# A change to a kernel

A Trainium2 kernel in Tile. Each change is traced through the code before it is run; then its result is given, and at the end why.

## The inputs

From the reference program:

~~~python
D_MODEL = 1024
BATCH = 1
SEQ = 512
DEPTH = 2
D_FF = 2816
NORM_EPS = 1e-6
FFN_RES_WEIGHT = 0.5
D_CONV = D_MODEL
CONV_WIDTH = 31
CONV_LN_EPS = 1e-5
MLA_HEADS = 8
Q_LORA = 512
KV_LORA = 256
QK_NOPE = 128
QK_ROPE = 64
V_HEAD = 128
ROPE_THETA = 10000.0
Q_BLOCK = 128
IN_COLS = 2 * D_CONV + Q_LORA + KV_LORA + QK_ROPE
OUT_COLS = D_CONV + MLA_HEADS * V_HEAD
RWKV_HEAD = 64
RWKV_HEADS = D_MODEL // RWKV_HEAD
DECAY_LORA = 64
AAA_LORA = 64
GATE_LORA = 128
RWKV_GN_EPS = 64e-5
N_SHIFT_MIX = 6
kernel_name = 'hybrid_conv_mla_rwkv7_macaron'
~~~

The reference program's inputs, by name, type and shape:

~~~text
x: float32 [1, 512, 1024]
positions: int32 [1, 512]
ffn_norm: float32 [2, 2, 1024]
ffn_w_gate: float32 [2, 2, 1024, 2816]
ffn_w_up: float32 [2, 2, 1024, 2816]
ffn_w_down: float32 [2, 2, 2816, 1024]
mix_norm_even: float32 [1, 1024]
w_in: float32 [1, 1024, 2880]
conv_w: float32 [1, 31, 1024]
conv_b: float32 [1, 1024]
conv_ln_g: float32 [1, 1024]
conv_ln_b: float32 [1, 1024]
q_norm: float32 [1, 512]
w_uq: float32 [1, 512, 1536]
kv_norm: float32 [1, 256]
w_ukv: float32 [1, 256, 2048]
w_out: float32 [1, 2048, 1024]
mix_norm_odd: float32 [1, 1024]
time_mu: float32 [1, 6, 1024]
w_r: float32 [1, 1024, 1024]
w_k: float32 [1, 1024, 1024]
w_v: float32 [1, 1024, 1024]
w_o: float32 [1, 1024, 1024]
w0: float32 [1, 1024]
w1: float32 [1, 1024, 64]
w2: float32 [1, 64, 1024]
a0: float32 [1, 1024]
a1: float32 [1, 1024, 64]
a2: float32 [1, 64, 1024]
g1: float32 [1, 1024, 128]
g2: float32 [1, 128, 1024]
k_k: float32 [1, 1024]
k_a: float32 [1, 1024]
r_k: float32 [1, 16, 64]
ln_x_g: float32 [1, 1024]
ln_x_b: float32 [1, 1024]
final_norm: float32 [1024]
~~~

## The kernel

This version passes the check below. Parts that the changes do not touch are left out, as marked.

~~~python
from contextlib import ExitStack, contextmanager
from itertools import zip_longest
import numpy as np
import concourse.bass as bass
import concourse.tile as tile
from concourse import mybir
from concourse.masks import make_identity
F32 = mybir.dt.float32
F32R = mybir.dt.float32r
I32 = mybir.dt.int32
AF = mybir.ActivationFunctionType
ALU = mybir.AluOpType
AX = mybir.AxisListType
P = 128
T = 512
# ... lines 16 to 20 left out
C = 64
NC = T // C
RAW, UNIT = 8, 4
DVE_CONV = 2
# ... lines 25 to 33 left out
ROWS = slice(0, 64), slice(64, P)
class Weights:
    def __init__(self, k, src, nblocks, name):
        self.k, self.src, self.n, self.name = k, src, nblocks, name
        self.q = self.loaded = 0
        self.raws, self.raw, self.hi, self.lo, self.home = [], None, None, None, k.wpool
    def load(self):
        k, q = self.k, self.loaded
        u, c, m = q // 16, q % 16, min(RAW, self.n - q)
        raw = k.wpool.tile([P, RAW * P], F32, tag="raw", name=f"{self.name}r{q}", bufs=k.nraw)
        k.nc.sync.dma_start(out=raw[:, : m * P], in_=self.src[u, :, c * P : (c + m) * P])
        self.raws.append(raw)
        self.loaded += m
    def next(self, n=1):
        k, nc, q = self.k, self.k.nc, self.q
        if q % RAW == 0:
            if self.loaded == q:
                self.load()
            self.raw = self.raws.pop(0)
        if q % UNIT == 0:
# ... lines 54 to 58 left out
            else:
                self.hi, self.lo = (k.tile(self.name + p, "xs", F32R) for p in "hl")
            nc.scalar.copy(out=self.hi[:, : m * P], in_=part)
            nc.vector.tensor_sub(self.lo[:, : m * P], part, self.hi[:, : m * P].bitcast(F32))
        self.q += n
        s = slice((q % UNIT) * P, (q % UNIT + n) * P)
        return self.hi[:, s], self.lo[:, s]
class Trunk:
    def __init__(self, tc, ctx, vecs):
# ... lines 68 to 70 left out
        self.dram = ctx.enter_context(tc.tile_pool(name="scratch", bufs=1, space=bass.MemoryType.DRAM))
# ... lines 72 to 78 left out
        nc.scalar.activation(out=self.mhalf, in_=self.ones[:, 0:8], func=AF.Copy, scale=-0.5)
        self.rest_mu = self.cpool.tile([P, 6 * KD], F32, name="rest_mu")
        nc.vector.tensor_scalar(out=self.rest_mu, in0=self.col("time_mu", 0, 6 * KD), scalar1=-1.0, scalar2=1.0, op0=ALU.mult, op1=ALU.add)
        self.x = [self.cpool.tile([P, T], F32, name=f"x{f}") for f in range(KD)]
# ... lines 83 to 85 left out
        self.xpool = ctx.enter_context(tc.tile_pool(name="operands", bufs=1))
    @contextmanager
    def phase(self, name, bufs, banks):
        self.bufs = bufs
        with self.tc.tile_pool(name=name, bufs=1, reuse_waits="tile") as self.apool:
# ... lines 91 to 93 left out
    def psum_banks(self, name, banks):
        self.banks = banks
        with self.tc.tile_pool(name=name + "_ps", bufs=1, space=bass.MemoryType.PSUM, reuse_waits="tile") as self.ps:
            yield
    def tile(self, name, tag="t", dt=F32, n=T):
        self.n += 1
        if tag == "xs":
            return self.xpool.tile([P, n], dt, tag=tag, name=f"{name}_{self.n}", bufs=16)
        return self.apool.tile([P, n], dt, tag=tag, name=f"{name}_{self.n}", bufs=self.bufs[tag])
# ... lines 103 to 105 left out
    def psum(self, name, tag="ps"):
        self.n += 1
        return self.ps.tile([P, T], F32, tag=tag, name=f"{name}_{self.n}", bufs=self.banks[tag])
    def col(self, name, k=0, n=1):
        part, c, _ = COLS[name]
        return self.vec[part][:, c + k : c + k + n]
# ... lines 112 to 122 left out
    def split(self, src, name, tag):
        hi, lo = self.tile(name + "h", tag, F32R), self.tile(name + "l", tag, F32R)
        self.nc.scalar.copy(out=hi, in_=src)
        self.nc.vector.tensor_sub(lo, src, hi.bitcast(F32))
        return hi, lo
    def sum_squares(self, tiles, tag="t"):
        nc = self.nc
        sqs = []
        for x in tiles:
# ... lines 132 to 135 left out
            sqs.append(sq)
        return sqs
    def token_mean(self, addends, count, tag="pt", eps=0.0):
        nc = self.nc
        ps = self.psum("tf", tag)
        for i, a in enumerate(addends):
# ... lines 142 to 156 left out
        ps = self.psum("bc", bank)
        nc.tensor.matmul(ps, lhsT=self.ones, rhs=dg, start=True, stop=True)
        return ps
    def await_norm(self, gain):
        self.n += 1
        self.gain, self.xs = gain, []
        self.squares = [self.cpool.tile([P, T], F32, tag="r", name=f"r{self.n}", bufs=2)]
    def finished(self, f):
        nc = self.nc
        g = self.col(self.gain, f)
        sq = self.tile("sq") if f else self.squares[0]
        self.xs.append((self.tile("xh", "xs", F32R), self.tile("xl", "xs", F32R)))
        hi, lo = self.xs[-1]
        def operand():
            nc.scalar.activation(out=hi, in_=self.x[f], func=AF.Copy, scale=g)
# ... lines 172 to 193 left out
    def dense_group(self, n, w, xs, tag="ps", between=None):
        out = [self.psum("grp", tag) for _ in range(n)]
        for k, x in enumerate(xs):
            for ps in out:
                self.product(ps, w.next(), x, k == 0, k == len(xs) - 1)
# ... lines 199 to 202 left out
    def ffn_body(self, name, gu, w_down, coming, gain, out, beside):
        nc = self.nc
        xs, beside = self.xs, iter(beside)
        dn = Weights(self, w_down, NJ * KD, name + "dn")
        first = self.dense_group(2 * FIRST, gu, xs, between=self.norm)
        r, rcol = self.squares[0], self.rcol
        hs, xt = [], []
        for j in range(NJ):
            if j < FIRST:
                ps = first[2 * j : 2 * j + 2]
            else:
                ps = [self.psum("g"), self.psum("u")]
                for p in ps:
                    self.dense(p, gu, xs)
# ... lines 217 to 222 left out
            hs.append(self.split(h, "h", "h"))
            if not coming and 0 <= j - FIRST < 8:
                xt.append(self.turned(*divmod(j - FIRST, 2)))
# ... lines 226 to 236 left out
    def rope_tables(self, pos):
# ... lines 238 to 243 left out
        nc.vector.tensor_scalar_mul(a, a, self.col("inv_freq"))
# ... lines 245 to 253 left out
        nc.scalar.activation(out=self.sin, in_=a, func=AF.Sin, scale=self.col("sign"))
        nc.scalar.activation(out=self.cos, in_=c, func=AF.Sin, scale=-1.0, bias=self.col("half_pi"))
    def rope(self, src, out):
        nc = self.nc
        sw, t = self.tile("sw"), self.tile("rt")
        nc.scalar.copy(out=sw[0:64, :], in_=src[64:128, :])
        nc.scalar.copy(out=sw[64:128, :], in_=src[0:64, :])
        nc.vector.tensor_mul(t, src, self.cos)
        nc.vector.tensor_mul(sw, sw, self.sin)
        nc.vector.tensor_add(out, t, sw)
    def latent(self, zs, gain, r, rcol):
# ... lines 265 to 274 left out
        for k, z in enumerate(zs):
            nc.vector.scalar_tensor_tensor(out=z, in0=z, scalar=self.col(gain, k), in1=rho, op0=ALU.mult, op1=ALU.mult)
            out.append(self.split(z, "lat", "a"))
        return out
    def dense(self, out, w, xs):
        for i, x in enumerate(xs):
            self.product(out, w.next(), x, i == 0, i == len(xs) - 1)
    def mixer(self, pos, *args):
        with self.phase("mixer", {"a": 16, "cx": 9, "cy": KD, "cv": KD + 1, "hp": 2, "p": 8, "t": 5, "ln": 3, "s1": 12}, {"ps": 3, "sc": 2, "pt": 2, "wo": 1}):
            self.load_vectors(self.apool, "mixer")
            self.rope_tables(pos)
            self.hd = self.dram.tile([KD - DVE_CONV, P, 2, T // 2 + 3], F32, name="hd")
            self.causal_mask()
            self.mixer_body(*args)
    def causal_mask(self):
        nc = self.nc
        self.mask = self.apool.tile([P, T], F32, tag="mask", name="mask", bufs=1)
        nc.gpsimd.memset(self.mask, 0.0)
        nc.gpsimd.affine_select(out=self.mask[:, T - P :], in_=self.mask[:, T - P :], pattern=[[-1, P]],
                                compare_op=ALU.is_ge, fill=-1e30, base=0, channel_multiplier=1)
    def shifted(self, c, pa, t):
        h = self.tile("hp", "hp", n=T + 6).rearrange("p (f u) -> p f u", f=2)
# ... lines 297 to 300 left out
    def conv_direct(self, c, h):
        nc = self.nc
        a, out = self.tile("ca", "cy"), self.tile("cv", "cv")
        nc.vector.tensor_scalar(out=a, in0=h, scalar1=self.col("conv_w", 31 * c + 30), scalar2=self.col("conv_d", c), op0=ALU.mult, op1=ALU.add)
        for s in range(1, 31):
            nc.vector.scalar_tensor_tensor(out=a[:, s:], in0=h[:, : T - s], scalar=self.col("conv_w", 31 * c + 30 - s), in1=a[:, s:],
                                           op0=ALU.mult, op1=ALU.add)
        nc.scalar.copy(out=out.rearrange("p (f u) -> p f u", f=2), in_=a.rearrange("p (u f) -> p f u", f=2))
        return out
    def conv_taps(self, c):
        nc = self.nc
        n, row = T // 2, T // 2 + 3
        ps, e = self.psum("cv", "pt"), self.tile("ce", "p")
        out = self.tile("cv", "cv")
        for half in range(2):
            part = slice(n * half, n * half + n)
            d = self.tile("cd", "cx")
            shape = [P, 16, 16, 2]
            nc.vector.tensor_mul(d.rearrange("p (m i f) -> p m i f", i=16, f=2),
                                 self.col("conv_t", 64 * (c - DVE_CONV) + 32 * half, 32).rearrange("p (m f) -> p m f", f=2).unsqueeze(2).to_broadcast(shape),
                                 self.col("diag", 0, 16).unsqueeze(1).unsqueeze(3).to_broadcast(shape))
            xs = []
            for i in range(4):
                if i % 2 == 0:
                    x = self.tile("cx", "cx")
                xs.append(x[:, n * (i % 2) : n * (i % 2) + n])
                src = self.hd[c - DVE_CONV, 64 * half + 16 * i : 64 * half + 16 * i + 16]
                nc.sync.dma_start(out=xs[i], in_=bass.AP(src.tensor, src.offset, [[row, 32], [1, 4], [1, n]]))
            for m in range(4):
                for i in range(4):
                    nc.tensor.matmul(ps[32 * i : 32 * i + 32, n * half + 4 * m : n * half + n], lhsT=d[:, 128 * i + 32 * m : 128 * i + 32 * m + 32],
                                     rhs=xs[i][:, : n - 4 * m], start=m == 0, stop=m == 3, skip_group_check=True)
            nc.scalar.activation(out=e[:, part], in_=ps[:, part], func=AF.Identity, bias=self.col("conv_b", 2 * c + half))
            nc.sync.dma_start(out=out[ROWS[half]], in_=e[:, part])
        return out
    def mixer_body(self, w_in, w_uq, w_uk, w_uv, w_out_attn, w_out_conv, coming):
        nc = self.nc
        scale = (128 + 64) ** -0.5
        xs = self.xs
        w = Weights(self, w_in, 23 * KD, "win")
        first = self.dense_group(3, w, xs, between=self.norm)
        r, rcol = self.squares[0], self.rcol
        cs, z = [], []
        def gated(c):
            ps = []
            for tag in ("ps", "sc"):
                ps.append(first.pop(0) if first else self.psum("cag", tag))
                if c > 1 or c == 1 and tag == "sc":
                    self.dense(ps[-1], w, xs)
            t = self.tile("gl")
            nc.vector.tensor_mul(t, ps[1], r)
            nc.scalar.activation(out=t, in_=t, func=AF.Tanh, scale=0.5)
# ... lines 353 to 355 left out
        for c in range(DVE_CONV):
            pa, t = gated(c)
            hc.append(self.tile("hc", "cy"))
            nc.vector.scalar_tensor_tensor(out=hc[c], in0=pa, scalar=0.5, in1=t, op0=ALU.mult, op1=ALU.mult)
        for i in range(6):
            ps = self.psum("lat")
            self.dense(ps, w, xs)
            z.append(self.tile("z", "cv"))
            nc.scalar.copy(out=z[i], in_=ps)
        ps = self.psum("kpe")
        self.dense(ps, w, xs)
# ... lines 367 to 370 left out
        for par in range(2):
            kpe.append(self.tile("kpe", "a"))
            nc.vector.tensor_scalar_mul(kpe[par], kr, self.col("parity", par))
        xq = self.latent(z[:4], "q_norm", r, rcol)
        xkv = self.latent(z[4:], "kv_norm", r, rcol)
        for c in range(DVE_CONV, KD):
            self.shifted(c, *gated(c))
            if c > DVE_CONV:
                cs.append(self.conv_taps(c - 1))
        cs.append(self.conv_taps(KD - 1))
# ... lines 381 to 384 left out
        for g in range(2):
            wb = [wv.next(4) for _ in range(2)]
            for b in range(4):
# ... lines 388 to 395 left out
                nc.scalar.copy(out=v[b][g], in_=ps)
        wq, wk = Weights(self, w_uq, 12 * 4, "wuq"), Weights(self, w_uk, 16, "wuk")
        def queries(h):
# ... lines 399 to 407 left out
            qn, kn = self.tile("qn", "xs"), self.tile("kn", "xs")
            nc.scalar.copy(out=qn, in_=psq)
            nc.scalar.copy(out=kn, in_=psk)
            return qn, kn, qpe
        def scores(h, qn, kn, qpe):
            out = []
            for i in range(4):
                n, q = (i + 1) * P, slice(i * P, (i + 1) * P)
# ... lines 416 to 420 left out
                nc.vector.tensor_tensor_reduce(out=p[:, :n], in0=ps[:, :n], in1=self.mask[:, T - n :], scale=-scale,
                                               scalar=3e38, op0=ALU.add, op1=ALU.min, accum_out=low)
                nc.scalar.activation(out=p[:, :n], in_=p[:, :n], func=AF.Exp, scale=-1.0, bias=low, accum_out=den)
                nc.vector.reciprocal(den, den)
                nc.vector.tensor_scalar_mul(p[:, :n], p[:, :n], den)
                out.append(p)
            return out
        def values(h, probs):
            po = self.psum("o")
            for i, p in enumerate(probs):
                n, q = (i + 1) * P, slice(i * P, (i + 1) * P)
# ... lines 432 to 435 left out
                nc.scalar.copy(out=pT[:, :n], in_=pt[:, :n])
# ... lines 437 to 439 left out
            return self.split(po, "o", "xs")
# ... lines 441 to 443 left out
        for h in range(8):
# ... lines 445 to 447 left out
            os.append(values(h, probs))
# ... lines 449 to 456 left out
    def close(self, w, xs, groups, tag, old=None):
        f = 0
        for n in groups:
            for ps in self.dense_group(n, w, xs, tag):
# ... lines 461 to 463 left out
    def conv_out(self, cs, w_out):
# ... lines 465 to 471 left out
            nc.vector.tensor_sub(a, a, mu)
        rs = self.spread_psum(self.inv_root(self.token_mean(self.sum_squares(cs, "ln"), D, "wo", 1e-5)), "ln", "wo")
        ys = []
        for c, a in enumerate(cs):
            nc.vector.scalar_tensor_tensor(out=a, in0=a, scalar=self.col("conv_ln_g", c), in1=rs, op0=ALU.mult, op1=ALU.mult)
            y, hi, lo = self.tile("cy", "hp", n=T + 6)[:, :T], self.tile("cyh", "cv", F32R), self.tile("cyl", "cy", F32R)
            nc.scalar.activation(out=y.rearrange("p (u f) -> p f u", f=2), in_=a.rearrange("p (f u) -> p f u", f=2), func=AF.Silu,
                                 bias=self.col("conv_ln_b", c))
            nc.vector.tensor_copy(hi, y)
            nc.vector.tensor_sub(lo, y, hi.bitcast(F32))
            ys.append((hi, lo))
        yield
        wo = Weights(self, w_out, KD * KD, "woc")
        for f in range(KD):
            ps = self.psum("wo", "wo")
            self.dense(ps, wo, ys)
            nc.vector.tensor_add(self.x[f], self.x[f], ps)
            yield
    def time_mix(self, src, coming):
        bufs = {"t": 13, "s": 6, "mx": 2, "q": 4, "so0": 2, "so1": 2, "m": 3, "hidh": 1, "hidl": 1}
        with self.phase("rwkv", bufs, {"ps": 2, "xy": 4, "pt": 2}):
            self.load_vectors(self.apool, "rwkv")
            self.recur(*self.time_mix_inputs(src), coming)
    def keep(self, name, dt=F32, n=T):
        return self.apool.tile([P, n], dt, tag=name, name=name, bufs=1)
    def time_mix_inputs(self, src):
        nc = self.nc
        def derived(name, src, mul, add):
            out = self.keep(name, n=src.shape[1])
            nc.vector.tensor_scalar(out=out, in0=src, scalar1=mul, scalar2=add, op0=ALU.mult, op1=ALU.add)
            return out
        self.half_w0 = derived("half_w0", self.col("w0", 0, KD), 0.5, 0.0)
        self.half_a0 = derived("half_a0", self.col("a0", 0, KD), 0.5, 0.0)
        self.half_ka = derived("half_ka", self.col("k_a", 0, KD), 0.5, 0.0)
        self.rest_ka = derived("rest_ka", self.col("k_a", 0, KD), -0.5, 1.0)
        self.neg_kk = derived("neg_kk", self.col("k_k", 0, KD), -1.0, 0.0)
        self.resets = self.apool.tile([P, T], F32, tag="resets", name="resets", bufs=1)
        nc.gpsimd.memset(self.resets, 1.0)
        nc.gpsimd.memset(self.resets[:, ::C], 0.0)
        self.zero = self.keep("zero", n=2)
        nc.gpsimd.memset(self.zero, 0.0)
# ... lines 513 to 522 stand in the diff
        hid, hg = self.lora_hidden(src["w_lora1"])
        xn = self.x
        w = {n: Weights(self, src[n], m, n) for n, m in
             (("w_r", 64), ("w_k", 64), ("w_v", 64), ("w_o", 64), ("w_g2", 8))}
        high = self.tc.high_priority
        self.yall = self.early_tile("ys", F32).rearrange("p (f t) -> p f t", f=KD)
        self.ys = [self.yall[:, f] for f in range(KD)]
        uv = self.keep("uv", n=KD * 2 * T).rearrange("p (f t) -> p f t", f=KD)
        self.pb, self.uv = uv, uv.rearrange("p f (c j v) -> p f c j v", c=NC, j=2)
        k, r, v = (self.project(xn, m, w[n], PROJ_GROUPS[n]) for m, n in ((2, "w_k"), (0, "w_r"), (3, "w_v")))
        raw, *wa = (self.tile("wa", "q", dt, n=KD * P) for dt in (F32, F32R, F32R))
# ... lines 534 to 540 stand in the diff
                vectors.append(self.decays(f, [t[:, f * P : (f + 1) * P] for t in wa], hid))
                if f:
                    self.chunk_vectors(f - 1, *vectors[f - 1])
        with high():
            self.chunk_vectors(7, *vectors[7])
        for f in range(KD):
            ps = next(r)
            with high():
                self.readout(f, self.receptance(f, ps, self.tile("ro", "s")))
            if f in (0, 4):
                self.solve(f // 4)
        for f in range(KD):
            ps = next(v)
            with high():
                self.values(f, ps)
                if f in (3, 5):
                    self.merge(f // 5)
        return hg, w, spill
    def gates(self, hg, w):
        nc = self.nc
        self.gate = []
# ... lines 562 to 570 stand in the diff
        old = []
        for k in range(KD):
            old.append(self.tile("xo"))
            self.nc.sync.dma_start(out=old[k], in_=spill[k])
        gated = gated + [self.split(self.ys[f], "yo", "xs") for f in range(4, KD)]
        self.await_norm(*coming)
        self.close(w, gated, RWKV_GROUPS, "xy", old)
    def split_early(self, f):
        return self.split_late(f, self.tile("yoh", "xs", F32R), self.tile("yol", "xs", F32R), slice(0, T - P))
    def split_late(self, f, hi, lo, ts=slice(T - P, T)):
        self.nc.scalar.copy(out=hi[:, ts], in_=self.ys[f][:, ts])
        self.nc.vector.tensor_sub(lo[:, ts], self.ys[f][:, ts], hi[:, ts].bitcast(F32))
        return hi, lo
    def project(self, xn, m, w, groups):
        xs = []
        for n in groups:
            out = [self.psum("pr", "xy") for _ in range(n)]
            for k in range(KD):
                if len(xs) <= k:
                    xs.append(self.mix_tile(xn, m, k))
                for ps in out:
                    self.product(ps, w.next(), xs[k], k == 0, k == KD - 1)
            yield from out
    def mix_tile(self, xn, i, k):
        c = KD * i + k
        nc = self.nc
        hi, lo = (self.tile(n, "xs", F32R) for n in ("xmh", "xml"))
        t = self.tile("mx", "mx")
        nc.scalar.activation(out=t, in_=xn[k], func=AF.Copy, scale=self.rest_mu[:, c : c + 1])
        nc.vector.scalar_tensor_tensor(out=t[:, 1:], in0=xn[k][:, : T - 1], scalar=self.col("time_mu", c), in1=t[:, 1:],
                                       op0=ALU.mult, op1=ALU.add)
        nc.scalar.copy(out=hi, in_=t)
        nc.vector.tensor_sub(lo, t, hi.bitcast(F32))
        return hi, lo
    def decays(self, f, w, hid):
        nc = self.nc
        pw, pa = self.psum("w", "xy"), self.psum("a", "xy")
        for n, (wp, hp) in enumerate(((0, 0), (0, 1), (1, 0))):
            for ps, q in zip((pw, pa), ROWS):
                nc.tensor.matmul(ps, lhsT=w[wp][q], rhs=hid[hp][q], start=n == 0, stop=n == 2)
        k = self.ys[f]
        s, a, gate, nkk = (self.tile(n) for n in ("s", "a", "gate", "nkk"))
        nc.scalar.activation(out=s, in_=pw, func=AF.Tanh, scale=0.5, bias=self.half_w0[:, f : f + 1])
        nc.scalar.activation(out=a, in_=pa, func=AF.Tanh, scale=0.5, bias=self.half_a0[:, f : f + 1])
        nc.vector.tensor_scalar(out=s, in0=s, scalar1=0.5, scalar2=0.5, op0=ALU.mult, op1=ALU.add)
        nc.vector.tensor_tensor_scan(out=s, data0=self.resets, data1=s, initial=0.0, op0=ALU.mult, op1=ALU.add)
        nc.scalar.activation(out=nkk, in_=k, func=AF.Copy, scale=self.neg_kk[:, f : f + 1])
        nc.scalar.activation(out=gate, in_=a, func=AF.Identity, scale=self.half_ka[:, f : f + 1], bias=self.rest_ka[:, f : f + 1])
        nc.vector.tensor_mul(k, k, gate)
        nc.scalar.activation(out=gate, in_=nkk, func=AF.Square)
        n = self.small("nk", 8)
        nc.vector.tensor_scalar_max(n, self.head_sums(gate), 1e-24)
        nc.gpsimd.tensor_tensor(out=n, in0=n, in1=self.mhalf, op=ALU.pow)
        return s, a, gate, nkk, n
    def chunk_vectors(self, f, c, a, e, nkk, n):
        nc = self.nc
        g, i = f // 4, f % 4
        pd, be = self.pb[:, f, :T], self.pb[:, f, T:]
        nc.scalar.activation(out=pd, in_=c, func=AF.Exp, scale=-DECAY)
        nc.scalar.activation(out=c, in_=c, func=AF.Exp, scale=DECAY)
        nc.gpsimd.tensor_copy(self.pc[:, f, :], pd[:, C - 1 :: C])
        nc.scalar.copy(out=e.rearrange("p (h v) -> p h v", v=64), in_=n.unsqueeze(2).to_broadcast([P, 8, 64]))
        inv = self.psum("sp", "pt")
        for b in range(4):
            nc.tensor.transpose(inv[:, b * P : (b + 1) * P], e[:, b * P : (b + 1) * P], self.ident)
        nc.vector.tensor_mul(nkk, nkk, inv)
        nc.vector.scalar_tensor_tensor(out=a, in0=a, scalar=1.0, in1=nkk, op0=ALU.add, op1=ALU.mult)
        nc.vector.scalar_tensor_tensor(out=be, in0=a, scalar=-0.5, in1=c, op0=ALU.mult, op1=ALU.mult)
        al, pv = (t.rearrange("p (c t) -> p c t", c=NC) for t in (nkk, pd))
        nc.vector.tensor_mul(al[:, :, 1:], al[:, :, 1:], pv[:, :, : C - 1])
        nc.vector.tensor_mul(c, c, self.ys[f])
        self.by_chunk(self.ard[:, f // 2, :, f % 2, 0], nkk)
        for j in range(2):
            r = ROWS[j]
            self.by_chunk(self.kbd[:, g, r, i, j], c[r])
# ... lines 646 to 652 stand in the diff
        nc.vector.tensor_mul(ro, pr, self.pb[:, f, :T])
        return ro
    def readout(self, f, ro):
        nc = self.nc
        self.by_chunk(self.ard[:, f // 2, :, f % 2, 1], ro)
        eb = self.tile("eb", "s")
        nc.vector.tensor_mul(eb.rearrange("p (c t) -> p c t", c=NC), self.chunk_products(self.pb[:, f, T:], ro).rearrange("p (c t) -> p c t", c=NC),
                             self.col("mask", C, C).unsqueeze(1).to_broadcast([P, NC, C]))
        self.by_chunk(self.ebd[:, f // 4, :, f % 4], eb)
    def by_chunk(self, out, t):
        self.nc.sync.dma_start(out=out.rearrange("c p t -> p c t"), in_=t.rearrange("p (c t) -> p c t", c=out.shape[0]))
    def chunk_products(self, a, b):
        ps = self.psum("ab")
        for c in range(NC):
            t = slice(c * C, c * C + C)
            for j in range(2):
                self.nc.tensor.matmul(ps[ROWS[1 - j], t], lhsT=a[ROWS[j], t], rhs=b[ROWS[j], t], start=True, stop=True)
        return ps
    def solve(self, g):
        nc = self.nc
        lt = self.tile("ls", "q", n=1024).rearrange("p (s t) -> p s t", s=32)
        tt = self.tile("ts", "q", n=1024).rearrange("p (s t) -> p s t", s=32)
        for h in range(2):
            s = slice(32 * h, 32 * h + 32)
            self.nc.sync.dma_start(out=lt[64 * h : 64 * h + 64], in_=self.ld[g][s, :, :, :, s].rearrange("s j i c t -> (j i c) s t"))
        nc.gpsimd.memset(tt, 0.0)
        nc.gpsimd.memset(tt.rearrange("p s t -> p (s t)")[:, ::33], 1.0)
        for j in range(31):
            shape = [P, j + 1, 31 - j]
# ... lines 682 to 708 stand in the diff
                q = slice(32 * n, 32 * n + 32)
                nc.tensor.matmul(ps[q, 32 * x : 32 * x + 32], lhsT=lq[q, x], rhs=tq[q, x], start=True, stop=True)
# ... lines 711 to 723 stand in the diff
        for j in range(2):
            nc.gpsimd.memset(uv[ROWS[1 - j], :, j], 0.0)
        vf = self.tile("vf")
        nc.scalar.copy(out=vf, in_=pv)
        ps = self.psum("vt")
        for c in range(NC):
            for j in range(2):
                h = slice(64 * j, 64 * j + 64)
                nc.tensor.matmul(ps[h, c * 64 : c * 64 + 64], lhsT=vf[:, c * C : c * C + C], rhs=self.col("center", 64 * j, 64),
                                 start=True, stop=True)
        for j in range(2):
            h = slice(64 * j, 64 * j + 64)
            nc.scalar.copy(out=uv[h, :, j], in_=ps[h].rearrange("p (c v) -> p c v", c=NC))
        ps = self.psum("bo", "pt")
        nc.tensor.matmul(ps, lhsT=self.col("same", 0, P), rhs=self.ys[f], start=True, stop=True)
        y = self.ys[f]
        nc.vector.tensor_mul(y, vf, ps)
    def head_sums(self, x):
        ps = self.psum("hs")
        for b in range(4):
            self.nc.tensor.matmul(ps[:, 2 * b : 2 * b + 2], lhsT=x[:, b * P : (b + 1) * P], rhs=self.col("same", 0, P)[:, ::64],
                                  start=True, stop=True)
        return ps[:, 0:8]
    def early_tile(self, name, dt):
        return self.early.tile([P, KD * T], dt, tag="early", name=name, bufs=1)
    def lora_load(self, w_lora, h):
        raw = self.wpool.tile([P, RAW * P], F32, tag="raw", name=f"wl1_{h}", bufs=self.nraw)
        self.nc.sync.dma_start(out=raw, in_=w_lora[:, h])
        return raw
    def lora_rows(self, wm, raw, k, shift):
        nc = self.nc
        w = raw[:, (k % 4) * 256 : (k % 4 + 1) * 256]
        wh, wl = wm[:, :256], wm[:, 256:]
        for i, cols in ((1, slice(0, 64)), (4, slice(64, P)), (5, slice(P, 256))):
            c = KD * i + k
            m = self.col("time_mu", c) if shift else self.rest_mu[:, c : c + 1]
            nc.scalar.activation(out=wh[:, cols], in_=w[:, cols], func=AF.Copy, scale=m)
            nc.vector.scalar_tensor_tensor(out=wl[:, cols], in0=w[:, cols], scalar=m, in1=wh[:, cols].bitcast(F32),
                                           op0=ALU.mult, op1=ALU.subtract)
    def lora_early(self, w_lora):
# ... lines 764 to 766 left out
        for k in range(EARLY):
            for shift in range(2):
                self.lora_rows(self.wm[:, (2 * k + shift) * T : (2 * k + shift + 1) * T], raw, k, shift)
            yield
    def lora_hidden(self, w_lora):
# ... lines 772 to 774 left out
        for k in range(KD):
            if k >= EARLY and raw is None:
                raw = self.lora_load(w_lora, 1)
            for shift in range(2):
                if k < EARLY:
                    wm = self.wm[:, (2 * k + shift) * T : (2 * k + shift + 1) * T]
                else:
                    wm = self.wpool.tile([P, UNIT * P], F32R, tag=("whi", "wlo")[shift], name=f"wm{k}{shift}", bufs=self.nsplit)
                    self.lora_rows(wm, raw, k, shift)
                wh, wl = wm[:, :256], wm[:, 256:]
                for n in range(2):
                    q = slice(P * n, P * n + P)
                    self.product(hs[2 * n + shift], (wh[:, q], wl[:, q]), self.xs[k], k == 0, k == KD - 1)
            if k == 0:
                with self.tc.high_priority():
                    self.norm()
        r = self.squares[0]
        xn = self.x
        for k in range(KD):
            nc.vector.scalar_tensor_tensor(out=xn[k], in0=self.x[k], scalar=self.col("mix_norm_odd", k), in1=r, op0=ALU.mult, op1=ALU.mult)
        t = self.tile("hid")
        hid, gate = ([self.keep(n + p, F32R) for p in "hl"] for n in ("hid", "hg"))
        def combine(t, cur, prev):
            before = self.tile("hp")
            nc.vector.tensor_mul(t, cur, r)
            nc.vector.tensor_mul(before, prev, r)
            nc.vector.tensor_add(t[:, 1:], t[:, 1:], before[:, : T - 1])
        combine(t, *hs[:2])
        nc.scalar.activation(out=t[0:64], in_=t[0:64], func=AF.Tanh)
        nc.scalar.copy(out=hid[0], in_=t)
        nc.vector.tensor_sub(hid[1], t, hid[0].bitcast(F32))
        t = self.tile("hg")
        combine(t, *hs[2:])
        nc.scalar.activation(out=t, in_=t, func=AF.Tanh, scale=0.5)
        nc.vector.tensor_scalar(out=t, in0=t, scalar1=0.5, scalar2=0.5, op0=ALU.mult, op1=ALU.add)
        nc.scalar.copy(out=gate[0], in_=t)
        nc.vector.tensor_sub(gate[1], t, gate[0].bitcast(F32))
        return hid, gate
    def recur(self, hg, w, spill, coming):
        nc = self.nc
        lo, hi = ROWS
        pairs = [(i, j, ROWS[j], ROWS[1 - j]) for i in range(4) for j in range(2)]
        states = [[self.x[2 * n + b].rearrange("p (i j v) -> p i j v", i=4, j=2) for b in range(2)] for n in range(2)]
        for s in states:
# ... lines 819 to 834 stand in the diff
            kb = self.tile("kb", "s").rearrange("p (i j t) -> p i j t", i=4, j=2)
            self.nc.sync.dma_start(out=kb, in_=self.kbd[c, b])
            if c % 2 == 0:
                load(c // 2, b)
            ar, eb = loaded[b]
            now = slice(C * (c % 2), C * (c % 2) + C)
            ps = self.psum("bt")
            for i in range(4):
                nc.tensor.transpose(ps[:, i * P : i * P + P], kb[:, i].rearrange("p j t -> p (j t)"), self.ident)
            bt = self.tile("bt")
            nc.scalar.copy(out=bt, in_=ps)
            ps = self.psum("G")
            for i, j, r, x in pairs:
                nc.tensor.matmul(ps[r, P * i : P * i + P], lhsT=kb[r, i, j], rhs=ar[i // 2][r, i % 2, :, now], start=True, stop=True)
            m = half(self.tile("m", "m", n=256))
            ps = ps.rearrange("p (i t) -> p i t", i=4)
            def mask(r, part):
                return self.col("mask", C * part, C)[r].unsqueeze(1).to_broadcast([r.stop - r.start, 4, C])
            nc.vector.tensor_mul(m, ps[:, :, 0:C], mask(slice(0, P), 0))
            for j in range(2):
                nc.scalar.copy(out=kb[ROWS[1 - j], :, j], in_=eb[ROWS[1 - j], :, now])
                nc.vector.tensor_mul(kb[ROWS[j], :, j], ps[ROWS[j], :, C:], mask(ROWS[j], 1))
            xy = self.psum("xy", "xy")
            for i in range(4):
                nc.tensor.matmul(xy[lo, P * i : P * i + P], lhsT=m[:, i], rhs=self.uv[:, 4 * b + i, c].rearrange("p j v -> p (j v)"),
                                 start=i == 0, stop=False, skip_group_check=True)
# ... lines 861 to 869 stand in the diff
            if c % 2 == 0:
                ys[b] = self.tile("y", "mx" if c % 4 == 0 else ("hidh", "hidl")[b])
            xv = xy.rearrange("p (i j v) -> p i j v", i=4, j=2)
            if c:
                for i in range(4):
                    for j in range(2):
                        nc.tensor.matmul(xy[ROWS[j], P * i : P * i + P], lhsT=ar[i // 2][:, i % 2, j],
                                         rhs=old[:, i].rearrange("p j v -> p (j v)"), start=False, stop=False, skip_group_check=True)
            for j in range(2):
                nc.scalar.copy(out=half(xp, ROWS[1 - j]), in_=xv[lo, :, j])
# ... lines 880 to 886 stand in the diff
            yield
            if c < NC - 1:
                ds = self.psum("ds", "pt")
                for i, j, r, x in pairs:
                    nc.tensor.matmul(ds[r, 64 * i : 64 * i + 64], lhsT=bt[:, P * i + 64 * j : P * i + 64 * j + 64], rhs=self.uv[:, 4 * b + i, c, j],
                                     start=True, stop=True)
                for j in range(2):
                    r, s = ROWS[j], new[ROWS[j], :, j]
                    inc = half(ds, r)
                    if c:
                        nc.vector.tensor_add(s, inc, old[r, :, j])
                        inc = s
                    nc.vector.tensor_mul(s, inc, self.pc[r, fs, c : c + 1].to_broadcast([64, 4, 64]))
                yield
            for i, j, r, x in pairs:
                nc.tensor.matmul(xv[hi, i, j], lhsT=kb[:, i, j], rhs=self.uv[:, 4 * b + i, c, j], start=False, stop=True,
                                 skip_group_check=True)
            nc.scalar.copy(out=ys[b][ROWS[c % 2]], in_=xy[hi])
        def group_norm(b):
            y, sq, n = ys[b], self.tile("ysq"), self.small("gn", 8)
            nc.scalar.activation(out=sq, in_=y, func=AF.Square)
            nc.vector.tensor_reduce(out=n, in_=sq.rearrange("p (h v) -> p h v", h=8), axis=AX.X, op=ALU.add)
            nc.vector.tensor_scalar(out=n, in0=n, scalar1=1.0 / 64, scalar2=64e-5, op0=ALU.mult, op1=ALU.add)
            nc.gpsimd.tensor_tensor(out=n, in0=n, in1=self.mhalf, op=ALU.pow)
            y = y.rearrange("p (h v) -> p h v", h=8)
            nc.vector.tensor_mul(y, y, n.unsqueeze(2).to_broadcast([P, 8, 64]))
            normed[b] = ys[b]
        def turn(p, b):
            yt, y = self.psum("yt", "pt"), normed[b]
            for i in range(4):
# ... lines 917 to 924 stand in the diff
        for c in range(NC - 1):
            ready.update({(c + 1, b): before(c + 1, b) for b in range(2)})
            for _ in zip_longest(*(chain(c, b, *ready.pop((c, b))) for b in range(2))):
                pass
            for b in range(2):
                if c % 2:
                    group_norm(b)
                elif c:
                    turn(c // 2 - 1, b)
        gated = [self.split_early(f) for f in range(4)]
        for _ in zip_longest(*(chain(NC - 1, b, *ready.pop((NC - 1, b))) for b in range(2))):
            pass
        with self.tc.high_priority():
            group_norm(0)
            turn(NC // 2 - 1, 0)
            for f in range(4):
                self.split_late(f, *gated[f])
        group_norm(1)
        turn(NC // 2 - 1, 1)
        self.time_mix_output(gated, w["w_o"], spill, coming)
    def turned(self, b, h):
        ps, out = self.psum("xt", "pt"), self.tile("xt", "xt")
        for i in range(4):
            self.nc.tensor.transpose(ps[:, i * P : (i + 1) * P], self.x[4 * h + i][:, b * P : (b + 1) * P], self.ident)
        self.nc.scalar.copy(out=out, in_=ps)
        return out
    def final(self, dn, hs, xt, rcol, gain, out):
        nc = self.nc
        gains = self.x[:2]
        for h in range(2):
            nc.sync.dma_start(out=gains[h], in_=gain[h * T : (h + 1) * T].partition_broadcast(P))
        half_r = self.small("hr")
        nc.vector.tensor_scalar_mul(half_r, rcol, 0.5)
        acc = [[self.psum("d", "ps" if b < 3 else "pt") for _ in range(2)] for b in range(4)]
        def add(j, b, h, w):
            x = [a[:, b * P : (b + 1) * P] for a in hs[j]]
            self.product(acc[b][h], x, w, j == 0, j == NJ - 1)
        for j in range(NJ - ENDING):
            for h in range(2):
                w = dn.next(4)
                for b in range(4):
                    add(j, b, h, w)
        ws = []
        for j in range(NJ - ENDING, NJ):
            for h in range(2):
                dn.home = self.xpool if len(ws) < 8 else dn.k.wpool
                ws.append(dn.next(4))
        for b in range(4):
            ss, ys = self.small("ss", 2), []
            for h in range(2):
# ... lines 975 to 980 left out
                ys.append(y)
# ... lines 982 to 986 left out
            nc.scalar.activation(out=ys[1], in_=ys[1], func=AF.Copy, scale=n)
            for h in range(2):
                nc.sync.dma_start(out=out[b * P : (b + 1) * P, h * T : (h + 1) * T], in_=ys[h])
def trunk(tc, ins, out):
    with ExitStack() as ctx:
# ... lines 992 to 996 left out
        with tc.tile_pool(name="early", bufs=1) as k.early:
# ... lines 998 to 1001 left out
PARTS = {
# ... lines 1003 to 1005 left out
    "rwkv": [("w0", KD), ("a0", KD), ("k_k", KD), ("k_a", KD), ("r_k", KD),
             ("ln_x_g", KD), ("ln_x_b", KD), ("mask", P), ("center", P), ("same", P)],
}
def _col_layout():
    n = 0
    for part, names in PARTS.items():
# ... lines 1012 to 1015 left out
        PARTS[part] = slice(start, n)
    return n
NCOLS = _col_layout()
def pack_vectors(inp):
    v = np.zeros((P, NCOLS), np.float32)
    def put(name, rows):
        a = np.asarray(rows, np.float32)
        v[:, COLS[name][2] : COLS[name][2] + a.shape[1]] = a
    def channels(name, a):
        put(name, np.asarray(a).reshape(-1, P).T)
# ... lines 1026 to 1034 left out
    put("conv_w", np.asarray(inp["conv_w"][0]).T.reshape(KD, P, 31)[:DVE_CONV].transpose(1, 0, 2).reshape(P, -1))
    put("conv_d", np.asarray(inp["conv_b"][0]).reshape(KD, P).T[:, :DVE_CONV])
    i = np.arange(P)
    put("diag", i[:, None] // 8 == np.arange(16)[None, :])
    put("conv_b", np.asarray(inp["conv_b"][0]).reshape(2 * KD, 64).T.repeat(2, 0))
    for name in ("mix_norm_odd", "w0", "a0", "k_k", "k_a", "r_k", "ln_x_g", "ln_x_b"):
# ... lines 1041 to 1043 left out
    s, t = p[:, None] % C, np.arange(C)[None, :]
    put("mask", np.concatenate([s < t, s <= t], 1))
    same = p[:, None] // 64 == p[None, :] // 64
# ... lines 1047 to 1054 left out
def pack_blocks(blocks):
    out = np.zeros((-(-len(blocks) // 16), P, 2048), np.float32)
    for q, b in enumerate(blocks):
# ... lines 1058 to 1063 left out
        yield from ((k, o) for k in range(nk) for o in outputs[n : n + size])
        n += size
def pack_weights(inp):
# ... lines 1067 to 1085 left out
    for pair in range(4):
        a, b = 2 * pair * 192, (2 * pair + 1) * 192
        cols.append(np.concatenate([a + 128 + half, b + 128 + half, a + 160 + half, b + 160 + half]))
# ... lines 1089 to 1108 left out
def kernel(**inputs):
# ... lines 1110 to 1116 left out
    arrays["x"] = np.ascontiguousarray(inp["x"][0].T.reshape(KD, P, T).transpose(1, 0, 2))
    nc = bacc.Bacc("TRN2", target_bir_lowering=False, num_devices=1)
    ins = {k: nc.dram_tensor(k, a.shape, mybir.dt.from_np(a.dtype), kind="ExternalInput").ap() for k, a in arrays.items()}
    out = nc.dram_tensor("out", (T, D), F32, kind="ExternalOutput").ap()
# ... lines 1121 to 1123 left out
    return np.ascontiguousarray(r.results[0]["out"]).reshape(1, T, D)
~~~

## The check

Each version is built for the chip and then run in the instruction-level simulator with its race detector on. The run must end, and the outputs must be finite and agree with the reference within bounds. A version can fail by a data race, a semaphore race, a deadlock, NaN or inf, wrong values, a read of memory that it has not written, or a refusal by the build. The simulator fills memory that was never written with NaN and refuses most reads of bytes that still belong to an earlier tile. Tile gives a tile its slot at its first write; tiles of one tag take their slots in the order in which the code first writes them, while other ready work may be reordered; a deadlock over slots is found when the kernel is built. The race detector takes semaphore waits and drains, with what follows from them, as order. Queue order serves between TensorE's matmuls and transposes, except in the row-tile case below; on another engine it does not order a compute instruction's write after an earlier compute instruction's read, whatever the distance. It also counts as data races, when nothing orders them, two engines on one PSUM bank and 32-partition quadrant, reads included; two matmuls from different row tiles of one tiling mode into one bank and quadrant; and two Pool instructions in which different Q7 cores both read or both write the same 16 partitions, the cores being counted from each operand's start partition. A wait on an engine's compute instruction covers its earlier compute instructions. Most reads of SBUF or PSUM bytes last written under another tensor's name are refused, padding included.

## Change 1, to the kernel above

~~~diff
--- before.py
+++ after.py
@@ -513,10 +513,10 @@
         self.pc = self.keep("pc", n=KD * NC).rearrange("p (f c) -> p f c", f=KD)
         self.kbd = self.dram.tile([NC, 2, P, 4, 2, C], F32, name="kbd")
         self.ard = self.dram.tile([NC // 2, 4, P, 2, 2, 2 * C], F32, name="ard")
-        self.ebd, self.ud = (self.dram.tile([NC // 2, 2, P, 4, 2 * C], F32, name=n) for n in ("ebd", "ud"))
+        self.ebd = self.dram.tile([NC // 2, 2, P, 4, 2 * C], F32, name="ebd")
         self.ld = [self.dram.tile([C, 2, 4, NC, C], F32, name=f"ld{g}") for g in range(2)]
-        self.td = [self.dram.tile([P, 32, 32], F32, name=f"td{g}") for g in range(2)]
-        self.tnd = [self.dram.tile([64, 32, 32], F32, name=f"tnd{g}") for g in range(2)]
+        self.td = [self.dram.tile([2, 16, 4, 32, 32], F32, name=f"td{g}") for g in range(2)]
+        self.tnd = [self.dram.tile([16, 4, 32, 32], F32, name=f"tnd{g}") for g in range(2)]
         spill = self.dram.tile([KD, P, T], F32, name="spill")
         for k in range(KD):
             self.nc.sync.dma_start(out=spill[k], in_=self.x[k])
@@ -534,7 +534,7 @@
         self.nc.sync.dma_start(out=raw, in_=src["w_wa"])
         nc.scalar.copy(out=wa[0], in_=raw)
         nc.vector.tensor_sub(wa[1], raw, wa[0].bitcast(F32))
-        vectors = []
+        vectors, self.inverse = [], []
         for f in range(KD):
             nc.scalar.copy(out=self.ys[f], in_=next(k))
             with high():
@@ -562,9 +562,8 @@
         for f in range(KD):
             ps = self.psum("g2", "xy")
             self.product(ps, w.next(), hg, True, True)
-            if f % 2 == 0:
-                self.gate.append(self.tile("gate", "q", n=2 * T).rearrange("p (f t) -> p f t", f=2))
-            nc.scalar.activation(out=self.gate[f // 2][:, f % 2], in_=ps, func=AF.Copy, scale=self.col("ln_x_g", f))
+            self.gate.append(self.x[4 + f] if f < 4 else self.tile("gate", "xs"))
+            nc.scalar.activation(out=self.gate[f], in_=ps, func=AF.Copy, scale=self.col("ln_x_g", f))
             nc.vector.scalar_tensor_tensor(out=self.ys[f], in0=self.ys[f], scalar=self.col("ln_x_b", f), in1=ps, op0=ALU.add, op1=ALU.mult)
     def time_mix_output(self, gated, w, spill, coming):
         nc = self.nc
@@ -646,7 +645,7 @@
             self.by_chunk(self.kbd[:, g, r, i, 1 - j], be[r])
         nc.scalar.copy(out=a, in_=self.chunk_products(be, nkk))
         for j in range(2):
-            self.nc.sync.dma_start(out=self.ld[g][:, j, i], in_=a[ROWS[1 - j]].rearrange("p (c t) -> p c t", c=NC))
+            self.nc.sync.dma_start(out=self.ld[g][:, j, i], in_=a[ROWS[j]].rearrange("p (c t) -> p c t", c=NC))
     def receptance(self, f, pr, ro):
         nc = self.nc
         nc.vector.scalar_tensor_tensor(out=self.ys[f], in0=pr, scalar=self.col("r_k", f), in1=self.ys[f], op0=ALU.mult, op1=ALU.mult)
@@ -682,27 +681,28 @@
             o = self.tile("so", f"so{g}", n=256)[:, : (j + 1) * (31 - j)].rearrange("p (s t) -> p s t", s=j + 1)
             nc.vector.tensor_mul(o, lt[:, j : j + 1, j + 1 :].to_broadcast(shape), tt[:, : j + 1, j : j + 1].to_broadcast(shape))
             nc.vector.tensor_add(tt[:, : j + 1, j + 1 :], tt[:, : j + 1, j + 1 :], o)
-        self.nc.sync.dma_start(out=self.td[g], in_=tt)
-        for h in range(4):
-            t = slice(8 * h, 8 * h + 8)
-            tn = self.tile("tn", f"so{g}", n=256).rearrange("p (t s) -> p t s", s=32)
+        for h in range(2):
+            self.nc.sync.dma_start(out=self.td[g][h].rearrange("x n s t -> n x (s t)"), in_=tt[64 * h : 64 * h + 64])
+        for h in range(2):
+            t = slice(16 * h, 16 * h + 16)
+            tn = self.tile("tn").rearrange("p (t s) -> p t s", s=32)
             nc.scalar.copy(out=tn[0:64], in_=tt[0:64, :, t].rearrange("p s t -> p t s"))
-            self.nc.sync.dma_start(out=self.tnd[g][:, t], in_=tn[0:64])
+            self.nc.sync.dma_start(out=self.tnd[g][:, :, t].rearrange("x n t s -> n x t s"), in_=tn[0:64])
     def merge(self, g):
         nc = self.nc
+        lq, tq, uq, zq = (self.tile(n).rearrange("p (x t) -> p x t", t=32) for n in ("lq", "tq", "uq", "zq"))
+        for n in range(4):
+            self.nc.sync.dma_start(out=lq[32 * n : 32 * n + 32], in_=self.ld[g][0:32].rearrange("s j i c t -> s (j i c) t")[:, 16 * n : 16 * n + 16, 32:64])
+        td, tnd = self.td[g][1, 0], self.tnd[g][0]
+        for out, src in ((tq, tnd), (uq, td)):
+            self.nc.sync.dma_start(out=out, in_=bass.AP(src.tensor, src.offset, [[32, P], [4096, 16], [1, 32]]))
         us = [self.tile("u", "q", n=2 * T).rearrange("p (x t) -> p x t", t=C) for _ in range(2)]
         for n, u in enumerate(us):
             nc.gpsimd.memset(u, 0.0)
             for j in range(2):
                 for h in range(2):
-                    s, x = slice(32 * h, 32 * h + 32), 64 * h + 32 * j + 16 * n
-                    self.nc.sync.dma_start(out=u[ROWS[1 - j]][s, :, s], in_=self.td[g][x : x + 16].rearrange("x s t -> s x t"))
-        lq, tq, uq, zq = (self.tile(n).rearrange("p (x t) -> p x t", t=32) for n in ("lq", "tq", "uq", "zq"))
-        for n in range(4):
-            q, x = slice(32 * n, 32 * n + 32), slice(16 * n, 16 * n + 16)
-            self.nc.sync.dma_start(out=lq[q], in_=self.ld[g][0:32].rearrange("s j i c t -> s (j i c) t")[:, x, 32:64])
-            self.nc.sync.dma_start(out=tq[q], in_=self.tnd[g][x].rearrange("x t s -> t x s"))
-            self.nc.sync.dma_start(out=uq[q], in_=self.td[g][64 + 16 * n : 80 + 16 * n].rearrange("x s t -> s x t"))
+                    s = slice(32 * h, 32 * h + 32)
+                    self.nc.sync.dma_start(out=u[ROWS[j]][s, :, s], in_=self.td[g][h, :, 2 * j + n].rearrange("x s t -> s x t"))
         ps = self.psum("z")
         for x in range(16):
             for n in range(4):
@@ -711,13 +711,12 @@
         nc.scalar.copy(out=zq.rearrange("p x t -> p (x t)"), in_=ps)
         for n in range(4):
             q, j = slice(32 * n, 32 * n + 32), n // 2
-            rows = slice(64 - 64 * j, 96 - 64 * j)
+            rows = slice(64 * j, 64 * j + 32)
             ps = self.psum("u", "pt")
             for x in range(16):
                 nc.tensor.matmul(ps[rows, 32 * x : 32 * x + 32], lhsT=zq[q, x], rhs=uq[q, x], start=True, stop=True)
             nc.scalar.copy(out=us[n % 2][rows, :, 32:64], in_=ps[rows].rearrange("p (x t) -> p x t", t=32))
-        for i in range(4):
-            self.by_chunk(self.ud[:, g, :, i], us[i // 2][:, NC * (i % 2) : NC * (i % 2) + NC].rearrange("p c t -> p (c t)"))
+        self.inverse.append(us)
     def values(self, f, pv):
         nc = self.nc
         uv = self.uv[:, f]
@@ -819,16 +818,13 @@
             for b in range(2):
                 for j in range(2):
                     nc.gpsimd.memset(s[b][ROWS[j], :, 1 - j], 0.0)
-        loaded, inverse = [None, None], [None, None]
+        loaded = [None, None]
         def load(p, b):
             ar = [self.tile("ar", "xs").rearrange("p (i j t) -> p i j t", i=2, j=2) for _ in range(2)]
             eb = self.tile("ebt", "xs").rearrange("p (i t) -> p i t", i=4)
             for t, src in ((ar[0], self.ard[p, 2 * b]), (ar[1], self.ard[p, 2 * b + 1]), (eb, self.ebd[p, b])):
                 self.nc.sync.dma_start(out=t, in_=src)
             loaded[b] = ar, eb
-        def load_inverse(p, b):
-            inverse[b] = self.tile("ut", "xs").rearrange("p (i t) -> p i t", i=4)
-            self.nc.sync.dma_start(out=inverse[b], in_=self.ud[p, b])
         def half(t, r=slice(0, P)):
             return t[r, 0:256].rearrange("p (i v) -> p i v", i=4)
         def before(c, b):
@@ -861,9 +857,7 @@
             nc.tensor.matmul(xy[hi, 0:2], lhsT=m[:, 0], rhs=self.zero, start=True, stop=False, skip_group_check=True)
             return [a[:, :, :, now] for a in ar], kb, bt, xy
         def chain(c, b, ar, kb, bt, xy):
-            if c % 2 == 0:
-                load_inverse(c // 2, b)
-            u = inverse[b][:, :, C * (c % 2) : C * (c % 2) + C]
+            us = self.inverse[b]
             old, new = (states[(c + n) % 2][b] for n in range(2))
             fs = slice(4 * b, 4 * b + 4)
             xp = self.tile("xp")
@@ -880,7 +874,7 @@
             yield
             tx = self.psum("tx", "pt")
             for i, j, r, x in pairs:
-                nc.tensor.matmul(tx[x, 64 * i : 64 * i + 64], lhsT=u[x, i], rhs=xp[x, 64 * i : 64 * i + 64], start=True, stop=True)
+                nc.tensor.matmul(tx[x, 64 * i : 64 * i + 64], lhsT=us[i // 2][x, NC * (i % 2) + c], rhs=xp[x, 64 * i : 64 * i + 64], start=True, stop=True)
             for j in range(2):
                 x = ROWS[1 - j]
                 nc.scalar.copy(out=self.uv[x, fs, c, j], in_=half(tx, x))
@@ -917,8 +911,8 @@
                 nc.tensor.transpose(yt[:, i * P : i * P + P], y[:, i * P : i * P + P], self.ident)
             yt, g = (t.rearrange("p (i t) -> p i t", i=4) for t in (yt, self.tile("gy")))
             fs, ts = slice(4 * b, 4 * b + 4), slice(p * P, p * P + P)
-            for i in range(2):
-                nc.vector.tensor_mul(g[:, 2 * i : 2 * i + 2], yt[:, 2 * i : 2 * i + 2], self.gate[2 * b + i][:, :, ts])
+            for i in range(4):
+                nc.vector.tensor_mul(g[:, i], yt[:, i], self.gate[4 * b + i][:, ts])
             nc.vector.tensor_add(self.yall[:, fs, ts], self.yall[:, fs, ts], g)
         ready, ys, normed = {(0, b): before(0, b) for b in range(2)}, [None, None], [None, None]
         self.gates(hg, w["w_g2"])
~~~

### Trace

1. The hunks in order.
- H1: `ud` goes; `td` becomes [2,16,4,32,32], `tnd` [16,4,32,32] (DRAM).
- H2: `self.inverse = []`.
- H3: gates go to `self.x[4..7]` and four "xs" tiles, no longer four "q" tiles.
- H4: `ld[g][:, j, i]` is written from `a[ROWS[j]]`.
- H5: `solve` writes `td` in two DMAs; `tn` becomes two "t" tiles of 512.
- H6: `merge` loads `tq`, `uq` by hand-built patterns; `u` rows become `ROWS[j]`.
- H7: `rows` becomes 64j..64j+32; `us` ("q") is kept; the `ud` store goes.
- H8, H9: `load_inverse` goes.
- H10: the `tx` matmul reads `us` directly.
- H11: `turn` multiplies per gate tile.

2. Head labelling (H4). `chunk_products` puts head j on `ps[ROWS[1 - j], t]`. Before, `ld[:, j]` took `a[ROWS[1 - j]]`, head j. Now `ld[:, j]` holds head 1-j. `merge` places it on `u[ROWS[j]]`. The chain reads `us[..][x, ...]` with `x = ROWS[1 - j]` for head j, that is `ld` index 1-j, which holds head j. The two swaps cancel.

3. The `td` layout (H1, H5). The partition of `tt` is 64h + 32j + 8i + c. With n outer (4) and x inner (16): n = 2j + i//2, x = 8(i%2) + c.
- `u` load: `td[g][h, :, 2 * j + n]` gives i//2 = n and x = 8(i%2)+c, matching `us[i // 2][x, NC * (i % 2) + c]`. For i=3, c=7: `us[1]`, index 15, the last of 16.
- Strides in `td[h]`: x 4096, n 1024, s 32, t 1. The pattern `[[32, P], [4096, 16], [1, 32]]` sends partition 32n+s to offset 1024n+32s. The largest offset is 4064+61440+31 = 65535, inside the 65536 elements.
- `uq` starts at `td[g][1, 0]`, the h=1 blocks, as rows 64.. did before. `tq` has partition 32n+t from `tnd`, as before.
- `lq[32n..]` takes x = 16n..16n+16 of (j i c), the same grouping. `tnd` is fully written by t = 0..16 and 16..32.

The index mapping holds at both ends.

4. Are the new DMA operands accepted? `"x n s t -> n x (s t)"` has shape [4,16,1024] and its source `tt[64h:64h+64]` has [64,32,32]. The `tnd` store is [4,16,16,32] against [64,16,32]. Element counts and order agree, 65536 and 32768, and the last runs are contiguous. The `tnd` side reduces to n, x and a run of 512. The Trainium skill does not say whether unequal shapes are refused, so this stays a residual risk. The hand-built patterns keep the tensor and offset of the DRAM tile and sit on the DRAM side.

5. PSUM in `merge` (H7). n=0,1 write partitions 0..31 and n=2,3 write 64..95. Each n has its own `self.psum("u", "pt")` tile, so matmuls from different row tiles do not share a live bank. The copy goes to `us[n % 2][rows]`, the same partitions, and rows 64j..64j+32 are the upper-right block of `ROWS[j]`. The `tx` matmul keeps its partitions; only the source of `lhsT` changed.

6. Tag "q", four slots, in write order: `raw`, `wa[0]`, `wa[1]` take three. `solve(0)` takes `lt`, `tt`: one free slot plus `raw`'s, released after the split. `wa` is last read by `decays(7)`, before `solve(1)` at f=4, so `lt`, `tt` of g=1 find slots.
- `merge(0)` needs two slots, held until chain 7. Both `lt`, `tt` of g=0 are released once `solve(0)` and its stores end.
- `merge(1)` needs two more, freed by the end of `solve(1)`, which does not wait on `merge`.
- Four `us` tiles then fill the tag. The gates that used to follow on "q" are gone, and no printed later line asks for "q".

No cycle arises here.

7. `self.x[4 + f]` as gate (H3). `states` uses `self.x[2 * n + b]`, that is x0..x3, so x4..x7 are separate. Their earlier readers are the spill DMA and `mix_tile`; Tile orders the write after them, as accesses to one tile. `close` rewrites `x` from `old`; its lines are left out. The last gate read is `turn(3, 1)`, traced before `close`. `time_mix_output` reloads from `spill`, so no residual is lost.

8. Tag "xs", sixteen slots, through `recur`. At the start the v-projection's 16 mix tiles are finished, because `next(v)` has run eight times.
- `before(0, b)`: 6 tiles. Gates 4..7: 4 tiles, live to the end for b=1. Total 10.
- c=1: `before(2, b)` loads 6 more while pair 0's `ar` still serves chain 1. Pair 0's `eb` was last read in `before(1)`, so live: 4 + 4 + 6 = 14.
- c=3 and c=5 repeat this with 14.
- Before the change the count was 4 `ar` + 2 `ut` + 6 = 12 at that point.
- After c=6, `before(7)` has released both `eb`. `split_early` adds 8: 4 gates + 4 `ar` + 8 = 16. That is exactly the limit; earlier it was 4 + 2 + 8 = 14.

Does the sixteenth wait on something after it? Its slot comes from pair 2's `ar` (done at chain 5) or pair 3's `eb` (done in `before(7)`), all earlier in the code. The slots come from a free pool, so the long-lived gates do not block a turn.

9. The tail. `turn(3, 1)` releases gates 4..7 and chain 7 releases the `ar` tiles, leaving 8 live. `self.split(self.ys[f], "yo", "xs")` for f=4..7 adds 8, reaching 16, as in the passing code. Those splits depend on `turn(3, 1)` anyway through `yall`.

10. Tag "t", thirteen slots. `tn` adds two short-lived tiles in `solve`, each released by its store. They wait for `tt`, but their slot comes at the first write. `lq`, `tq`, `uq`, `zq` now come before `us` in the code. `merge` waits for `solve`, which needs only "so" and one "t" slot. In `values`, `vf` is one more. Four to eight merge tiles plus `tn` and `vf` stay under 13.

11. H11. `g[:, i]`, `yt[:, i]` and `gate[4 * b + i][:, ts]` are all [128,128]. One input is in PSUM, one in SBUF from partition 0. b=0 reads x4..x7, b=1 the "xs" gates, and all are written whole in `gates` before the first `turn`.

12. Removed blocks. The `ud` store and load carried the order from `merge` to the chain. The matmul now reads `us` itself, after the memset, the diagonal DMAs and the copies into that tile. The memset covers all 128 partitions, so the lower-left block is zero rather than unwritten. SBUF does not grow: no tag gains slots or size.

13. Weighing. The relabelling cancels, the patterns stay in bounds, and both slot counts reach their limits without passing them. The riskiest new access is the `tx` matmul reading `us` through the whole recurrence, closed by H3 taking the gates off "q". Next is the 16-of-16 count on "xs", closed by the last read of `eb` in `before(7)`. A refusal of the unequal DMA shapes remains possible but is not shown by any printed line. The forecast is a pass.

Verdict before the run: it passes the check (chance of passing: 66 in 100).

### Result

The version passed the check.

## Why change 1 passed

A near version failed with a data race:

~~~text
PsumBankConflict: PSUM bank conflict (core 0): PE WRITE(u_1433_13591) and the earlier PE WRITE(u_1433_13591) both use PSUM bank 6, partitions 0-31, and nothing orders them: the earlier instruction is PE instruction #7504 and engine PE is only synchronized with PE instructions through #7498. PSUM collision: two Tensor Engine matmuls from different row tiles (stationary operands at SBUF partitions 0 and 32, tiling mode 32x32) write the same PSUM bank quadrant (partitions 0-31 and 0-31) without ordering. The PE array runs different row tiles of one tiling mode concurrently; on trn2 this is NRT error 1004 (PSUM_COLLISION) at 4 or more fp32 columns per matmul and silently wrong sums at 1-2 column [cut]
~~~

From that version to this one (the hunks that bear on the fault; 2 others are left out):

~~~diff
--- before.py
+++ after.py
@@ -682,16 +682,17 @@
             nc.vector.tensor_mul(o, lt[:, j : j + 1, j + 1 :].to_broadcast(shape), tt[:, : j + 1, j : j + 1].to_broadcast(shape))
             nc.vector.tensor_add(tt[:, : j + 1, j + 1 :], tt[:, : j + 1, j + 1 :], o)
-        self.nc.sync.dma_start(out=self.td[g], in_=tt)
+        for h in range(2):
+            self.nc.sync.dma_start(out=self.td[g][h].rearrange("x n s t -> n x (s t)"), in_=tt[64 * h : 64 * h + 64])
         for h in range(2):
             t = slice(16 * h, 16 * h + 16)
             tn = self.tile("tn").rearrange("p (t s) -> p t s", s=32)
             nc.scalar.copy(out=tn[0:64], in_=tt[0:64, :, t].rearrange("p s t -> p t s"))
-            self.nc.sync.dma_start(out=self.tnd[g][:, t], in_=tn[0:64])
+            self.nc.sync.dma_start(out=self.tnd[g][:, :, t].rearrange("x n t s -> n x t s"), in_=tn[0:64])
     def merge(self, g):
         nc = self.nc
         lq, tq, uq, zq = (self.tile(n).rearrange("p (x t) -> p x t", t=32) for n in ("lq", "tq", "uq", "zq"))
         for n in range(4):
-            self.nc.sync.dma_start(out=lq[32 * n : 32 * n + 32], in_=self.ld[g][0:32].rearrange("s j i c t -> s (j i c) t")[:, n::4, 32:64])
-        td, tnd = self.td[g][64], self.tnd[g][0]
+            self.nc.sync.dma_start(out=lq[32 * n : 32 * n + 32], in_=self.ld[g][0:32].rearrange("s j i c t -> s (j i c) t")[:, 16 * n : 16 * n + 16, 32:64])
+        td, tnd = self.td[g][1, 0], self.tnd[g][0]
         for out, src in ((tq, tnd), (uq, td)):
             self.nc.sync.dma_start(out=out, in_=bass.AP(src.tensor, src.offset, [[32, P], [4096, 16], [1, 32]]))
@@ -709,13 +710,11 @@
                 nc.tensor.matmul(ps[q, 32 * x : 32 * x + 32], lhsT=lq[q, x], rhs=tq[q, x], start=True, stop=True)
         nc.scalar.copy(out=zq.rearrange("p x t -> p (x t)"), in_=ps)
-        for n, u in enumerate(us):
+        for n in range(4):
+            q, j = slice(32 * n, 32 * n + 32), n // 2
+            rows = slice(64 * j, 64 * j + 32)
             ps = self.psum("u", "pt")
-            for m in range(16):
-                for j in range(2):
-                    q, x = slice(m % 4 * 32, m % 4 * 32 + 32), 8 * j + 4 * n + m // 4
-                    nc.tensor.matmul(ps[64 * j : 64 * j + 32, 32 * m : 32 * m + 32], lhsT=zq[q, x], rhs=uq[q, x], start=True, stop=True)
-            for j in range(2):
-                rows = slice(64 * j, 64 * j + 32)
-                nc.scalar.copy(out=u[rows, :, 32:64], in_=ps[rows].rearrange("p (x t) -> p x t", t=32))
+            for x in range(16):
+                nc.tensor.matmul(ps[rows, 32 * x : 32 * x + 32], lhsT=zq[q, x], rhs=uq[q, x], start=True, stop=True)
+            nc.scalar.copy(out=us[n % 2][rows, :, 32:64], in_=ps[rows].rearrange("p (x t) -> p x t", t=32))
         self.inverse.append(us)
     def values(self, f, pv):
~~~

The weak place is the second matmul loop of `merge`. With `rows = slice(64 * j, 64 * j + 32)`, n=0 and n=1 both write PSUM partitions 0-31, from operands `zq[q, x]` that start at partitions 0 and 32.

The rule comes from the Trainium skill, "PSUM — Partial Sum Buffer": two TensorE writes from different row tiles of one tiling mode into one bank and quadrant, with nothing to order them, collide. The message gives the same rule and agrees with the page.

The protecting line is `ps = self.psum("u", "pt")` inside `for n in range(4)`, with `q` fixed for each n, so each tile sees one row tile. This structure already stood in the original kernel.

The near version loaded `lq` with `n::4` and read the flat `td[g][64]`, which spreads one head's blocks over all four quadrants. Its loop took `q` from `m % 4 * 32` inside one tile. The message names a `u` tile, bank 6, operands at partitions 0 and 32 and output partitions 0-31. The pair is likely j=0 with `m % 4` equal to 0 and 1. At 32 columns per matmul, the message and the page both give error 1004.

The `"x n s t -> n x (s t)"` store keeps 16 consecutive blocks in each quadrant, which preserves the per-n loop. Behaviour on the chip: not run.

The trace in hindsight. Step 5 decided it: "Each n has its own" PSUM tile. Step 13 ranked other risks above this one, which the near version broke.

Step 10 is false in "needs only "so" and one "t" slot": `solve` also takes two "q" tiles, `ls` and `ts`, counted in step 6. Its total, 8 + 2 + 1 = 11, stands. The offset 65535 and the "xs" counts 10, 14 and 16 recount correctly.

The pass settles step 4's doubt, since the build accepted the unequal DMA shapes. It also shows no slot deadlock on "q" or "xs".

Step 7 rested on the left-out body of `close`, and its list of earlier readers is incomplete: `lora_hidden` also reads `self.x[k]`, scaling it in place, an access of the same tile that Tile orders too. Step 8 did not weigh the printed `else` of `Weights.next`, which takes "xs" tiles under a condition that is left out. Step 9 closed on "as in the passing code".

To carry over. When a change regroups 32-partition matmul operands or moves their output rows, list for each PSUM tile the operand start partition and the output quadrant of every matmul. Two different row tiles of one tiling mode writing one bank and quadrant need separate tiles, or a wait or an explicit drain between them.
